# A change to a kernel

A Trainium2 kernel in raw Bass. Each change is traced through the code before it is run; then its result is given, and at the end why.

## The inputs

From the reference program:

~~~python
D_MODEL = 1024
BATCH = 1
SEQ = 256
DEPTH = 1
D_MIX = D_MODEL
HEAD_DIM = 64
D_ATTN = D_MIX // 2
N_Q_HEADS = D_ATTN // HEAD_DIM
N_KV_HEADS = 2
Q_PER_KV = N_Q_HEADS // N_KV_HEADS
WINDOW = 128
BLOCK = WINDOW
D_SSM = D_MIX - D_ATTN
SSM_GROUP = 16
N_SSM_GROUPS = D_SSM // SSM_GROUP
STATE = 64
D_KV = N_KV_HEADS * HEAD_DIM
D_IN = D_ATTN + 2 * D_KV + D_SSM
D_FF = ((8 * D_MODEL // 3 + 127) // 128) * 128
N_MOD = 9
EPS = 1e-6
DEPTH_2 = 2
RMS_EPS = 1e-6
D_FF_2 = 2816
MACARON_WEIGHT = 0.5
N_EVEN = (DEPTH_2 + 1) // 2
N_ODD = DEPTH_2 // 2
POOL_WIDTH = D_MODEL // 2
POOL_GROUPS = 4
POOL_GROUP_DIM = POOL_WIDTH // POOL_GROUPS
POOL_WINDOWS = (2, 4, 8, 16)
HYENA_WIDTH = D_MODEL // 2
HYENA_ORDER = 2
HYENA_SHORT_CONV = 3
HYENA_POS_DIM = 33
HYENA_FILTER_HIDDEN = 64
HYENA_FAST_DECAY_PCT = 0.3
HYENA_SLOW_DECAY_PCT = 1.5
HYENA_DECAY_TARGET = 1e-2
EVEN_IN_WIDTH = POOL_WIDTH + (HYENA_ORDER + 1) * HYENA_WIDTH
EVEN_OUT_WIDTH = POOL_WIDTH + HYENA_WIDTH
def setup_inputs(seed=0):
    out = dict(first_inputs(seed))
    for name, value in second_inputs(seed + 1).items():
        if name != "x":
            out[name + "_2"] = value
    return out
def setup_inputs(seed=0):
    import zlib
    import numpy as np
    out = dict(_drawn_inputs(seed))
    spreads = {}
    factors = {'g_pre_ff1': 3.622,
     'g_post_ff1': 4.798,
     'ssm_a_re': 8.0,
     'ssm_log_step': 2.886,
     'ssm_b_re': 3.159,
     'ssm_b_im': 3.277,
     'ssm_c_re': 3.066,
     'ssm_c_im': 3.217,
     'ssm_b_glu': 8.0,
     'g_attn_out': 2.694,
     'g_ssm_out': 3.086,
     'g_pre_ff2': 3.872,
     'g_post_ff2': 5.959,
     'pool_scale_2': 3.084,
     'mla_q_norm_g_2': 8.0,
     'mla_kv_norm_g_2': 8.0}
    for name, (base, spread) in spreads.items():
        noise = np.random.default_rng([zlib.crc32(name.encode()), seed]).standard_normal(out[name].shape)
        drawn = base * np.exp(spread * noise) if base else spread * noise
        out[name] = __import__('jax').numpy.asarray(drawn.astype(out[name].dtype))
    for name, factor in factors.items():
        out[name] = (out[name] * factor).astype(out[name].dtype)
    return out
~~~

## The kernel

This version passes the check below. Parts that the changes do not touch are left out, as marked.

~~~python
import math
from contextlib import ExitStack
import numpy as np
import concourse.bass as bass
from concourse import mybir
F32 = mybir.dt.float32
F32R = mybir.dt.float32r
I32 = mybir.dt.int32
ALU = mybir.AluOpType
ACT = mybir.ActivationFunctionType
AX = mybir.AxisListType
P = 128
D = 1024
KT = D // P
SEQ = 256
# ... lines 16 to 35 left out
STAGES = [("ffn", 0), ("mix1", 0), ("ffn", 1), ("ffn", 2), ("mix2", 0), ("ffn", 3),
          ("ffn", 4), ("mix3", 0), ("ffn", 5)]
SIZE = {"ffn": FFN_PANELS, "mix1": MIX1_PANELS, "mix2": MIX2_PANELS, "mix3": MIX3_PANELS}
FIRST = {}
TOTAL = 0
for _s in STAGES:
    FIRST[_s] = TOTAL
# ... lines 43 to 45 left out
for _name, _n in (("c", 8), ("b_ada", 72), ("g_pre", 24), ("norm_g", 48), ("pool_scale", 4),
                  ("conv_b", 12), ("conv_w", 36), ("bias", 8), ("g_attn", 4), ("g_ssm", 4),
# ... lines 48 to 59 left out
def build_program(nc, panels, ada, cols, rows, sinks, ssm_mats, skip, tables, pool_mats, rope, near,
                  pool_w, decay, mlp_w, feats, x_in, out, spectrum, last_stage):
    ctx = ExitStack()
    with ctx:
# ... lines 64 to 71 left out
        h_hi = sb("h_hi", [P, KT, SEQ], F32R)
# ... lines 73 to 119 left out
        bank = [ctx.enter_context(nc.psum_tensor(f"bank{i}", [P, 512], F32)) for i in range(8)]
# ... lines 121 to 123 left out
        lo_ready = sem("lo_ready")
        panel_used = sem("panel_used")
# ... lines 126 to 139 left out
        def split_hi(act, g0, i=0):
            slot = g0 % RING
            act.wait_ge(raw_loaded[slot], 16 * (g0 // RING + 1) + 16 * i)
            if g0 >= RING:
                act.wait_ge(panel_used, g0 - (RING - 1) + RING * i)
            act.activation(w_hi[:, slot, :], raw[:, slot, :], ACT.Copy).then_inc(hi_ready, 1)
        def split_lo(dve, g0, i=0):
            slot = g0 % RING
            dve.wait_ge(hi_ready, g0 + 1 + RING * i)
            dve.tensor_tensor(w_lo[:, slot, :], raw[:, slot, :], w_hi[:, slot, :].bitcast(F32),
                              ALU.subtract).then_inc(lo_ready, 1)
        def act_panels(act, first, n):
            for g in range(first, min(first + n, TOTAL)):
                split_hi(act, g)
        def dve_panels(dve, first, n):
            for g in range(first, min(first + n, TOTAL)):
                split_lo(dve, g)
# ... lines 157 to 162 left out
        def channel_product(pe, out_ap, g0, i=0, k_tiles=KT, at=0, k0=0, used=True, norm=None):
# ... lines 164 to 172 left out
            if used:
                mm.then_inc(panel_used, 1)
# ... lines 175 to 180 left out
        def token_product(pe, g0, xh, xl, start, stop, i=0, result=True):
# ... lines 182 to 185 left out
                if stop and result and q < 3:
                    mm.then_inc(result_ready, 1)
            mm.then_inc(panel_used, 1)
        def last_two_products(pe, g0, x0, x1, ready, order):
            a, b, c, d = order
            pe.wait_ge(lo_ready, g0 + 1)
            for q in (a, b, c):
                token_quarter(pe, g0, q, *x0, False, False)
            pe.wait_ge(*ready)
            pe.wait_ge(lo_ready, g0 + 2)
            for q in (a, b):
                token_quarter(pe, g0 + 1, q, *x1, False, True).then_inc(result_ready, 1)
            token_quarter(pe, g0, d, *x0, False, False).then_inc(panel_used, 1)
            token_quarter(pe, g0 + 1, c, *x1, False, True).then_inc(result_ready, 1)
        def last_quarter(pe, at):
            kind, n = STAGES[at]
            x = (f_hi[:, 1, :], f_lo[:, 1, :]) if kind == "ffn" else (h_hi[:, 7, :], h_lo[:, 7, :])
            token_quarter(pe, FIRST[(kind, n)] + SIZE[kind] - 1, by_quarter(at)[3], *x, False,
                          True).then_inc(panel_used, 1)
        result_ready = sem("result_ready")
        square_done = sem("square_done")
        rstd_done = sem("rstd_done")
        diag_done = sem("diag_done")
        turned = sem("turned")
        h_hi_done = sem("h_hi_done")
        h_lo_done = sem("h_lo_done")
        x_done = sem("x_done")
        SS, RS, RSS, RRS = 0, 4, 6, 10
        MINUS_HALF = 60
        diag = sb("diag", [P, MT, P])
        rstd_row = region(0, SEQ)
        row_product = sem("row_product")
# ... lines 218 to 223 stand in the diff
        def by_quarter(at):
            return (0, 2, 1, 3) if plain(at + 1) and at >= PLAIN else (0, 1, 2, 3)
        def rows_before(n):
            return sum(plain(j) for j in range(n))
        def norm_scalars(n):
            if n in (0, 1, 2):
                return pre_scale[:, n, :], mods[:, 2 * n, :]
            at, _ = COLS["norm_g"]
            return C[:, at + (n - 3) * KT:at + (n - 2) * KT], None
        def mean_square(act, q, source, at):
            return act.activation(squares[:, q, :], source, ACT.Square, scale=D ** -0.5,
                                  accum_out=stat[:, at + q:at + q + 1])
        def quarter(q):
            return slice((q % 2) * 512, (q % 2) * 512 + 512)
        def norm_act_squares(act, n, lo=0, hi=4):
            if n == 0:
                act.wait_ge(x_loaded, 32)
            for i in range(lo, hi):
                q = by_quarter(n - 1)[i]
                if n:
                    act.wait_ge(x_done, 4 * (n - 1) + i + 1)
                mean_square(act, q, X[:, q // 2, quarter(q)], SS).then_inc(square_done, 1)
        def turned_out(n, k):
            b, half = (4 + k % 4, k // 4) if plain(n) else (4 + k // 2, k % 2)
            return bank[b][:, half * SEQ:(half + 1) * SEQ]
        def of_channel(n, k):
            return KT * n + (k if plain(n) else k | 1) + 1
        def norm_act_rest(act, n):
            sc, sh = norm_scalars(n)
            for k in range(KT):
                act.wait_ge(turned, of_channel(n, k))
                if sh is not None and k in BY_ACT:
                    act.activation(h32[:, k, :], turned_out(n, k), ACT.Identity, scale=sc[:, k:k + 1],
# ... lines 257 to 262 stand in the diff
            order(pool.tensor_scalar(rs, two[:, 0:1], two[:, 1:2], EPS, ALU.add, ALU.add))
            return pool.tensor_tensor(rs, rs, stat[:, MINUS_HALF:MINUS_HALF + 1], ALU.pow)
        def norm_act(act, n):
            if plain(n):
                norm_act_squares(act, n, 0, 2)
                norm_act_rest(act, n)
                norm_act_squares(act, n, 2, 4)
            else:
                norm_act_squares(act, n)
                if n < len(STAGES):
                    norm_act_rest(act, n)
        def row_act(act, n):
            act.wait_ge(row_product, rows_before(n) + 1)
            act.activation(rstd_row[:, :], row_bank(n)[:, 0:SEQ], ACT.Copy).then_inc(row_done, 1)
        def row_bank(n):
            return bank[3 if STAGES[n][0] == "ffn" else 6]
        def row_pe(pe, n):
            pe.wait_ge(diag_done, 2 * n + 2)
            for m in range(MT):
                mm = pe.matmul(row_bank(n)[:, m * P:(m + 1) * P], ones[:, :], diag[:, m, :], start=True,
                               stop=True)
            mm.then_inc(row_product, 1)
        def norm_pool(pool, n, order):
            for m in range(MT):
                pool.wait_ge(square_done, 4 * n + (3 + m if by_quarter(n - 1)[1] == 2 else 2 * m + 2))
                rstd_pool(pool, order, SS, RS, m).then_inc(rstd_done, 1)
        def diag_dve(dve, n):
            for m in range(MT):
                dve.wait_ge(rstd_done, 2 * n + m + 1)
                dve.tensor_scalar(diag[:, m, :], ident[:, :], stat[:, RS + m:RS + m + 1], None,
                                  ALU.mult).then_inc(diag_done, 1)
        def half_dve(dve, order):
            order(dve.tensor_scalar(stat[:, HALF_RS:HALF_RS + 2], stat[:, RS:RS + 2], 0.5, None, ALU.mult))
        def low_dve(dve, n, order, lo=0, hi=KT):
            sc, sh = norm_scalars(n)
            for k in range(lo, hi):
                dve.wait_ge(h_hi_done, of_channel(n, k))
                ps = turned_out(n, k)
                hi_part = h_hi[:, k, :].bitcast(F32)
                if sh is None:
                    ins = dve.scalar_tensor_tensor(out=h_lo[:, k, :], in0=ps, scalar=sc[:, k:k + 1],
                                                   in1=hi_part, op0=ALU.mult, op1=ALU.subtract)
                else:
                    if k not in BY_ACT:
                        order(dve.tensor_scalar(h32[:, k, :], ps, sc[:, k:k + 1], sh[:, k:k + 1],
# ... lines 308 to 313 stand in the diff
            tr = pe.transpose(turned_out(n, k)[:, m * P:(m + 1) * P], X[:, m, k * P:(k + 1) * P], ident[:, :])
            if m == MT - 1:
                tr.then_inc(turned, 1)
        def keep_busy(pe, to, times):
            for _ in range(times):
                pe.matmul(bank[to][:, 0:P], ones[:, :], ones[:, :], start=True, stop=True)
        def norm_turn_pe(pe, n):
            if n:
                keep_busy(pe, 7, 24)
            for k in range(KT):
                for m in range(MT):
                    if k == 0:
                        pe.wait_ge(diag_done, 2 * n + m + 1)
                    mm = pe.matmul(turned_out(n, k)[:, m * P:(m + 1) * P], X[:, m, k * P:(k + 1) * P],
                                   diag[:, m, :], start=True, stop=True)
                mm.then_inc(turned, 1)
        def norm_pe(pe, n, first):
            if plain(n):
                for m in range(MT):
                    pe.wait_ge(x_done, added(n, 0, m))
                    for k in range(4):
                        turn_pe(pe, n, k, m)
                if n - 1 >= PLAIN:
                    last_quarter(pe, n - 1)
                for k in range(4):
                    pe.wait_ge(h_lo_done, KT * n + k + 1)
                    first(k)
                    for m in range(MT):
                        pe.wait_ge(x_done, added(n, 1, m))
                        turn_pe(pe, n, 4 + k, m)
                for k in range(4, KT):
# ... lines 345 to 361 left out
        def gates_before(n):
            return FT * sum(plain(STAGES.index(("ffn", j))) for j in range(n))
# ... lines 364 to 371 left out
        def ffn_pe(pe, n):
            base, s0, at = FIRST[("ffn", n)], FT * n, STAGES.index(("ffn", n))
# ... lines 374 to 379 left out
            def first_up(k):
# ... lines 381 to 385 left out
                for g, out in ((base, gate_out(at, 0)), (base + 1, up_out(at, 0))):
                    mm = product3(pe, out, w_hi[:, g % RING, w], w_lo[:, g % RING, w], h_hi[:, k, :],
                                  h_lo[:, k, :], k == 0, k == KT - 1)
                    if k == KT - 1:
                        mm.then_inc(panel_used, 1)
# ... lines 391 to 432 left out
        def ffn_act(act, n, order):
            base, s0, at = FIRST[("ffn", n)], FT * n, STAGES.index(("ffn", n))
            def hidden(f, i=0):
# ... lines 436 to 439 left out
                else:
                    act.wait_ge(panel_used, base + (3 * f + 1 if f else 2) + RING * i)
# ... lines 442 to 445 left out
            def tiles(lo, hi):
                with act.Fori(lo, hi) as i:
                    for f in (2, 3):
                        for j in range(3):
                            split_hi(act, base + 3 * f + 2 + j, i)
                        hidden(f, i)
            act_panels(act, base + 3, 2)
# ... lines 453 to 457 left out
            act_panels(act, base + 5, 3)
# ... lines 459 to 474 left out
            elif n == 1:
                for f in range(2, FT - 2):
                    act_panels(act, base + 3 * f + 2, 3)
# ... lines 478 to 482 left out
            for f in (FT - 2, FT - 1):
                act_panels(act, base + 3 * f + 2, 3)
                hidden(f)
            act_panels(act, base + 3 * FT + 2, 1)
        def ffn_dve(dve, n, order):
            base, s0, at = FIRST[("ffn", n)], FT * n, STAGES.index(("ffn", n))
            def hidden(f, i=0, between=None):
                if plain(at):
                    if f == 0:
                        dve.wait_ge(row_done, rows_before(at) + 1)
                    dve.wait_ge(panel_used, base + (3 * f if f else 2) + RING * i)
# ... lines 494 to 500 left out
                dve.wait_ge(panel_used, base + (3 * f + 1 if f else 2) + RING * i)
# ... lines 502 to 508 left out
            def tiles(lo, hi, middle=False):
                with dve.Fori(lo, hi) as i:
                    for f in (2, 3):
                        for j in range(3):
                            split_lo(dve, base + 3 * f + 2 + j, i)
# ... lines 514 to 519 left out
            dve_panels(dve, base + 3, 2)
# ... lines 521 to 523 left out
            dve_panels(dve, base + 5, 3)
# ... lines 525 to 527 left out
            if n == 0:
# ... lines 529 to 531 left out
                for f in (2 * KT + 2, 2 * KT + 3):
                    dve_panels(dve, base + 3 * f + 2, 3)
# ... lines 534 to 536 left out
                for f in (FT - 2, FT - 1):
                    dve_panels(dve, base + 3 * f + 2, 3)
# ... lines 539 to 545 left out
                dve_panels(dve, base + 3 * FT + 2, 1)
                return
            elif n == 1:
                dve.wait_ge(acc_ready, 48)
                for f in range(2, FT - 2):
                    dve_panels(dve, base + 3 * f + 2, 3)
# ... lines 552 to 559 left out
            for f in (FT - 2, FT - 1):
                dve_panels(dve, base + 3 * f + 2, 3)
                hidden(f)
            dve_panels(dve, base + 3 * FT + 2, 1)
# ... lines 564 to 566 left out
        def last_panel(kind, n):
            return FIRST[(kind, n)] + SIZE[kind]
        def wait_result(eng, at, kind, n, q):
            i = by_quarter(at).index(q)
            if i < 3:
                eng.wait_ge(result_ready, 3 * at + i + 1)
            else:
                eng.wait_ge(panel_used, last_panel(kind, n))
# ... lines 575 to 677 left out
        def gate_pe(pe, r, part, banks, second_wait=None):
            pe.wait_ge(ada_used, (ADA_GATE_1, ADA_GATE_2, ADA_GATE_2 + KT)[r])
            for half, b in enumerate(banks):
                if half and second_wait:
                    pe.wait_ge(*second_wait)
                pe.matmul(bank[b][:, :], ones[:, :], part[:, half * 512:half * 512 + 512],
                          start=True, stop=True).then_inc(gate_sums, 1)
        def gate_dve(dve, r, banks, order):
            dve.wait_ge(gain_loaded, 16 * (r + 1))
            for half, b in enumerate(banks):
                dve.wait_ge(gate_sums, 2 * r + half + 1)
                row = row_of(r)[:, half * 512:half * 512 + 512]
# ... lines 690 to 723 left out
        def gate_2_pool(pool, order):
# ... lines 725 to 739 left out
            for o in range(2):
                f = filter_scale[:, 4 * o:4 * o + 4]
                pool.tensor_tensor(f, f, stat[:, MINUS_HALF:MINUS_HALF + 4], ALU.pow).then_inc(filter_scaled, 1)
# ... lines 743 to 809 left out
        def wide(ap, *shape):
            return ap.unsqueeze(2).to_broadcast([ap.shape[0], 16, shape[0]])
# ... lines 812 to 932 left out
        filter_scaled = sem("filter_scaled")
# ... lines 934 to 995 left out
        def piece_pe(pe, f):
            if f in LAYER_TILES:
                layer_pe(pe, LAYER_TILES.index(f))
            for o in range(2):
                if f in TAP_TILES[o]:
                    taps_pe(pe, o, TAP_TILES[o].index(f))
                if f in DFT_TILES[o]:
                    spectrum_rows_pe(pe, o, DFT_TILES[o].index(f))
# ... lines 1004 to 1035 left out
        def piece_dve(dve, order, f):
            if f in LAYER_TILES:
                layer_dve(dve, order, LAYER_TILES.index(f))
            for o in range(2):
                if f in TAP_TILES[o]:
                    taps_dve(dve, order, o, TAP_TILES[o].index(f))
# ... lines 1042 to 1079 left out
        def piece_first_act(act, f):
            for o in range(2):
                if f in DFT_TILES[o]:
                    spectrum_rows_act(act, o, DFT_TILES[o].index(f))
        def piece_act(act, order, f):
            if f in LAYER_TILES:
                layer = LAYER_TILES.index(f)
# ... lines 1087 to 1139 left out
        NEGMAX, SUMS, SINK, RDEN = range(4)
# ... lines 1141 to 1177 left out
        M1 = FIRST[("mix1", 0)]
# ... lines 1179 to 1251 left out
        def mix1_pe(pe):
            def first_channels(k):
# ... lines 1254 to 1258 left out
                if k == KT - 1:
                    mm.then_inc(panel_used, 1)
# ... lines 1261 to 1329 left out
        def by_query(row, half, wide=2):
            return row.rearrange("p (k j b) -> p k j b", k=2, b=wide)[:, :, 2 * half:2 * half + 2, :]
        def mix1_act(act, order):
            def project(j):
                split_hi(act, M1 + 3 + j)
                act.wait_ge(panel_used, M1 + j + 1)
# ... lines 1336 to 1341 left out
                else:
                    ins = act.activation(q_t[:, (5, 6, 8, 9).index(j), :], src, ACT.Copy, scale=HD ** -0.5)
# ... lines 1344 to 1348 left out
            def exps(half):
                act.wait_ge(sc_max, 3 * half + 3)
                sink = by_query(m1_small[:, SINK, :], half)
                order(act.activation(sink, sink, ACT.Exp))
                for n in range(4):
                    head = BY_QUERY[4 * half + n]
                    for b, c in ((0, slice(0, P)), (1, slice(P, 3 * P))):
                        i = 2 * head + b
                        act.activation(scores[:, head, c], scores[:, head, c], ACT.Exp,
                                       bias=m1_small[:, NEGMAX, i:i + 1],
# ... lines 1359 to 1397 left out
            act_panels(act, M1 + 13, 3)
# ... lines 1399 to 1402 left out
            for n in range(4):
                act.wait_ge(panel_used, M1 + 11 + n // 2)
                act.activation(gate_in[:, n, :], bank[6 + n // 2][:, (n % 2) * SEQ:(n % 2 + 1) * SEQ],
                               ACT.Sigmoid, bias=col("b_glu", n)).then_inc(sig_done, 1)
# ... lines 1407 to 1414 left out
            act_panels(act, M1 + 16, 2)
# ... lines 1416 to 1418 left out
            act_panels(act, M1 + 18, 2)
# ... lines 1420 to 1423 left out
            act_panels(act, M1 + 20, 3)
        def rot_of(part, b):
            return rot[:, part, 4 * b:4 * b + 4, :].rearrange("p q t -> p (q t)").unsqueeze(1).to_broadcast(
# ... lines 1427 to 1476 left out
        def mix1_dve(dve, order):
            def bias(i):
                head = BY_QUERY[i]
                dve.wait_ge(sc_product, i + 1)
                then(dve, dve.scalar_tensor_tensor(out=scores[:, head, :], in0=near_sb,
                                                   scalar=2.0 ** -(head + 1),
                                                   in1=bank[i % 2][:, 0:384], op0=ALU.mult,
                                                   op1=ALU.add), sc_biased, i + 1)
                order(dve.tensor_reduce(max3[:, head, :],
                                        scores[:, head, :].rearrange("p (b k) -> p b k", b=3),
                                        AX.X, ALU.max))
            def maxima(half):
                most = [by_query(max3.rearrange("p h c -> p c h")[:, c, :], half, 1)[:, :, :, 0] for c in range(3)]
                sink = by_query(sink_row, half, 1)[:, :, :, 0]
                mx, sx = by_query(m1_small[:, NEGMAX, :], half), by_query(m1_small[:, SINK, :], half)
# ... lines 1492 to 1496 left out
                dve.wait_ge(sc_max, 3 * half + 2)
                dve.tensor_scalar(mx, mx, -1.0, None, ALU.mult).then_inc(sc_max, 1)
            def attention_out():
# ... lines 1500 to 1505 left out
                for b in range(2):
                    r = rd[:, :, b].unsqueeze(2).to_broadcast([P, 8, HD])
# ... lines 1508 to 1510 left out
            for j in range(4):
                split_lo(dve, M1 + 3 + j)
# ... lines 1513 to 1515 left out
            split_lo(dve, M1 + 7)
            dve.wait_ge(rot_ready, 2)
            dve.wait_ge(near_loaded, 32)
            for s in range(4):
# ... lines 1520 to 1522 left out
                bias(2 * s)
                bias(2 * s + 1)
                if s < 2:
                    split_lo(dve, M1 + 8 + s)
            maxima(1)
            for j in range(10, 13):
                split_lo(dve, M1 + j)
# ... lines 1530 to 1536 left out
            for j in range(3):
                split_lo(dve, M1 + 13 + j)
# ... lines 1539 to 1552 left out
            dve_panels(dve, M1 + 16, 2)
# ... lines 1554 to 1563 left out
            dve_panels(dve, M1 + 18, 2)
# ... lines 1565 to 1567 left out
                dve.tensor_tensor(h_lo[:, r, :], h32[:, r, :], h_hi[:, r, :].bitcast(F32),
                                  ALU.subtract).then_inc(m_lo, 1)
            dve_panels(dve, M1 + 20, 3)
        forward = region(4096, 2, MT, SEQ)
        inverse = region(5120, 2, MT, SEQ)
        averages = region(6144, 4 * MT, SEQ)
        pool_ws = region(8192, 4, P)
        filters = region(8704, 8, 512)
        a_tok = region(12800, MT, 512)
        averaged = region(13824, 4, SEQ)
        conv = region(14848, 12, SEQ)
        z_tok = region(17920, MT, 512)
        product = region(18944, 4, 512)
        terms = region(20992, 4, 512)
        z_bias = region(23040, 4, SEQ)
        z_sum = region(24064, 2, SEQ)
        part = region(768, 2, SEQ)
        part_scaled = sem("part_scaled")
        m2_loaded = sem("m2_loaded")
        a_evac = sem("a_evac")
        conv_centre = sem("conv_centre")
        conv_done = sem("conv_done")
        averages_done = sem("averages_done")
        averages_evac = sem("averages_evac")
        grouped_done = sem("grouped_done")
        z_turned = sem("z_turned")
        z_evac = sem("z_evac")
        z_spectrum = sem("z_spectrum")
        spectra_product = sem("spectra_product")
        z_back = sem("z_back")
        z_biased = sem("z_biased")
        z_done = sem("z_done")
# ... lines 1600 to 1606 stand in the diff
            pool.dma_start(forward, pool_mats[4:6].rearrange("i p m t -> p i m t")).then_inc(m2_loaded, 16)
            pool.dma_start(inverse, pool_mats[6:8].rearrange("i p m t -> p i m t")).then_inc(m2_loaded, 16)
            pool.dma_start(averages.rearrange("p (i m) t -> p i m t", m=MT),
                           pool_mats[0:4].rearrange("i p m t -> p i m t")).then_inc(m2_loaded, 16)
            pool.dma_start(pool_ws, pool_w).then_inc(m2_loaded, 16)
# ... lines 1612 to 1634 stand in the diff
        def turn_z_pe(pe, o):
            for c in range(4):
                pe.wait_ge(*((z_done, c + 1) if o else (conv_done, c + 1)))
                for m in range(MT):
                    tr = pe.transpose(bank[2 + m][:, c * P:(c + 1) * P],
                                      conv[:, c, m * P:(m + 1) * P], ident[:, :])
                    if c == 3:
                        tr.then_inc(z_turned, 1)
        def mix2_pe(pe):
            def first_tokens(k):
                g, w = M2 + k // 2, slice(512 * (k % 2), 512 * (k % 2) + 512)
                pe.wait_ge(lo_ready, g + 1)
                for m in range(MT):
                    t = slice(m * P, (m + 1) * P)
                    mm = product3(pe, bank[m][:, :], w_hi[:, g % RING, w], w_lo[:, g % RING, w],
                                  h_hi[:, k, t], h_lo[:, k, t], k == 0, k == KT - 1, weights_move=True)
                if k % 2:
                    mm.then_inc(panel_used, 1)
            norm_pe(pe, 4, first_tokens)
            def parts(lo, hi):
                for j in range(lo, hi):
                    if j >= 2:
                        pe.wait_ge(part_scaled, j - 1)
                    channel_product(pe, bank[4 + j % 2][:, 0:SEQ], M2 + 4 + j)
            parts(0, 4)
            pe.wait_ge(m2_loaded, 16 * 5)
            pe.wait_ge(a_evac, 2)
            for g in range(4):
                for m in range(MT):
                    mm = pe.matmul(bank[6 + g // 2][:, (g % 2) * SEQ:(g % 2 + 1) * SEQ],
                                   a_tok[:, m, g * P:(g + 1) * P], averages[:, MT * g + m, :],
                                   start=m == 0, stop=m == MT - 1)
                if g % 2:
                    mm.then_inc(averages_done, 1)
            parts(4, 6)
            turn_z_pe(pe, 0)
            parts(6, 8)
            for g in range(4):
                if g % 2 == 0:
                    pe.wait_ge(averages_evac, g // 2 + 1)
                mm = pe.matmul(bank[6 + g // 2][:, (g % 2) * SEQ:(g % 2 + 1) * SEQ], pool_ws[:, g, :],
# ... lines 1676 to 1687 stand in the diff
                pe.wait_ge(m2_lo, k // 2 + 1 if k < 4 else k - 1)
                token_product(pe, M2 + 16 + k, h_hi[:, k, :], h_lo[:, k, :], k == 0, False)
            pe.wait_ge(m2_lo, 5)
            last_two_products(pe, M2 + 22, (h_hi[:, 6, :], h_lo[:, 6, :]), (h_hi[:, 7, :], h_lo[:, 7, :]),
                              (m2_lo, 6), by_quarter(4))
        def mix2_act(act, order):
            def centre(j):
                act.wait_ge(part_scaled, j + 1)
                tile = (j + 8) % 12
                act.activation(conv[:, j, :], part[:, j % 2, :], ACT.Identity,
                               scale=col("conv_w", 12 + tile),
                               bias=col("conv_b", tile)).then_inc(conv_centre, 1)
            def evac_z(n):
                for m in range(MT):
                    act.wait_ge(z_turned, n + m + 1)
                    act.activation(z_tok[:, m, :], bank[2 + m][:, :], ACT.Copy).then_inc(z_evac, 1)
            def high(lo, hi):
                r = slice(lo, hi)
                act.activation(h_hi[:, r, :], h32[:, r, :], ACT.Copy).then_inc(m2_hi, 1)
            def bias(o):
                for c in range(4):
# ... lines 1709 to 1715 stand in the diff
                act.wait_ge(rstd_done, 2 * 4 + m + 1)
# ... lines 1717 to 1723 stand in the diff
                        act.wait_ge(averages_done, b + 1)
                        act.activation(averaged[:, 2 * b:2 * b + 2, :].rearrange("p g t -> p (g t)"),
                                       bank[6 + b][:, :], ACT.Copy).then_inc(averages_evac, 1)
                if j == 6:
# ... lines 1728 to 1744 stand in the diff
                high(k, k + 1)
            act_panels(act, M2 + 26, 1)
        def mix2_dve(dve, order):
            def scale_part(j):
                dve.wait_ge(panel_used, M2 + 5 + j)
                dve.tensor_tensor(part[:, j % 2, :], bank[4 + j % 2][:, 0:SEQ], rstd_row[:, :],
                                  ALU.mult).then_inc(part_scaled, 1)
            def taps_of(j):
                dve.wait_ge(conv_centre, j + 1)
                tile = (j + 8) % 12
                src, dst = part[:, j % 2, :], conv[:, j, :]
                order(dve.scalar_tensor_tensor(out=dst[:, 1:SEQ], in0=src[:, 0:SEQ - 1],
                                               scalar=col("conv_w", tile), in1=dst[:, 1:SEQ],
                                               op0=ALU.mult, op1=ALU.add))
                then(dve, dve.scalar_tensor_tensor(out=dst[:, 0:SEQ - 1], in0=src[:, 1:SEQ],
# ... lines 1760 to 1770 stand in the diff
                then(dve, dve.tensor_tensor(product[:, 2 * f + 1, :], terms[:, 1, :], terms[:, 2, :],
                                            ALU.add), spectra_product, 4 * o + 2 * f + 2)
# ... lines 1773 to 1779 stand in the diff
                                            z_sum[:, c % 2, :], conv[:, 4 + 4 * o + c, :],
                                            ALU.mult), z_done, 4 * o + c + 1)
            def low(n, lo, hi):
                dve.wait_ge(m2_hi, n)
# ... lines 1784 to 1790 stand in the diff
                split_lo(dve, M2 + 7 + j)
# ... lines 1792 to 1810 stand in the diff
                gate(1, c)
                low(2 + c, 3 + c, 4 + c)
            low(6, 7, 8)
            dve_panels(dve, M2 + 26, 1)
        SCALE = 96 ** -0.5
        q_rows = region(4096, MLA_HEADS, SEQ)
        k_rows = region(8192, MLA_HEADS, SEQ)
        values = region(12288, MT, D)
        probs = region(14336, 2, 512)
        probs_by_key = region(15360, 2, 512)
        attended = region(16384, MT, D)
        rope_t = region(18432, 2, SEQ)
        kv_scaled = region(18944, SEQ)
        kv_latent = region(19200, SEQ)
        latent_sq = region(19712, 3, SEQ)
        k_turn = region(20992, 2, SEQ)
        latent_rms_diag = region(21504, MT, P)
        soft = region(23552, 4, 2 * MLA_HEADS)
        MAX3, NEG3, SUM3, REC3 = range(4)
        Q_BANKS = (4, 5, 6, 7, 0, 2, 4, 5)
        K_BANKS = (6, 7, 1, 3)
        ROPE = slice(64, 128)
        NOPE = slice(0, 64)
        rstd_squared = stat[:, 12:14]
        q_scale = stat[:, 14:16]
        rope_loaded = sem("rope_loaded")
        latent_squares = sem("latent_squares")
        latent_sums = sem("latent_sums")
        latent_diag = sem("latent_diag")
        latent_rows = sem("latent_rows")
        latent_done = sem("latent_done")
# ... lines 1842 to 1859 left out
        M3 = FIRST[("mix3", 0)]
# ... lines 1861 to 1865 left out
        def mix3_pool(pool):
# ... lines 1867 to 1870 left out
            pool.dma_start(k_rows[ROPE, :, :], k_turn[ROPE, 0, :].unsqueeze(1).to_broadcast(
# ... lines 1872 to 1874 left out
        def mix3_pe(pe):
            def first_latents(k):
# ... lines 1877 to 1879 left out
                for j in range(2):
# ... lines 1881 to 1883 left out
                    if k == KT - 1:
                        mm.then_inc(panel_used, 1)
# ... lines 1886 to 1891 left out
            def q_pair(p):
# ... lines 1893 to 1903 left out
                mm.then_inc(panel_used if p % 2 else heads_product, 1)
# ... lines 1905 to 1996 left out
            out_quarter(3).then_inc(panel_used, 1)
# ... lines 1998 to 2008 left out
        def wait_q_pair(eng, p):
            if p % 2:
                eng.wait_ge(panel_used, M3 + 5 + p // 2)
            else:
                eng.wait_ge(heads_product, p // 2 + 1)
        def wait_keys(eng, b):
            if b < 3:
                eng.wait_ge(heads_product, b + 5)
            else:
                eng.wait_ge(panel_used, M3 + 9)
        TURNED_BANKS = (0, 2, 4, 5)
        def mix3_act(act, order):
# ... lines 2021 to 2032 left out
            act_panels(act, M3 + 3, 3)
            act.wait_ge(panel_used, M3 + 2)
# ... lines 2035 to 2039 left out
            act_panels(act, M3 + 6, 1)
            act.wait_ge(panel_used, M3 + 3)
            square(1, bank[2][:, 0:SEQ])
            q_hi(1, bank[2][:, 0:SEQ])
            act_panels(act, M3 + 7, 1)
            q_nope(0)
            q_nope(1)
            act_panels(act, M3 + 8, 1)
# ... lines 2048 to 2051 left out
            act_panels(act, M3 + 9, 2)
            q_nope(4)
            q_nope(5)
            act_panels(act, M3 + 11, 1)
# ... lines 2056 to 2061 left out
            for h in range(MLA_HEADS):
# ... lines 2063 to 2065 left out
                for m in range(MT):
                    i = 2 * h + m
                    act.activation(probs[:, h % 2, SEQ * m:SEQ * m + SEQ],
                                   bank[4 + h % 2][:, SEQ * m:SEQ * m + SEQ], ACT.Exp,
                                   scale=q_scale[:, m:m + 1], bias=soft[:, NEG3, i:i + 1],
                                   accum_out=soft[:, SUM3, i:i + 1]).then_inc(soft_exp, 1)
                if h == 1:
                    act.wait_ge(panel_used, M3 + 10)
                    for half in range(2):
                        act.activation(values[:, 0, 512 * half:512 * half + 512], bank[half][:, :],
                                       ACT.Copy).then_inc(heads_act, 1)
                if h in (1, 3, 5, 7):
                    split_hi(act, M3 + 12 + h // 2)
# ... lines 2079 to 2082 left out
            act_panels(act, M3 + 16, 5)
        def mix3_dve(dve, order):
# ... lines 2085 to 2093 left out
            def q_rope(p):
                wait_q_pair(dve, p)
                dve.tensor_tensor(q_rows[ROPE, 2 * p:2 * p + 2, :], pair_of(Q_BANKS[p])[ROPE, :, :],
                                  rope_t[ROPE, 0, :].unsqueeze(1).to_broadcast([64, 2, SEQ]),
                                  ALU.mult).then_inc(q_rope_read, 1)
            dve_panels(dve, M3 + 3, 3)
            order(dve.tensor_tensor(rstd_squared, stat[:, RS:RS + 2], stat[:, RS:RS + 2], ALU.mult))
            q_lo(0, bank[0][:, 0:SEQ])
            dve_panels(dve, M3 + 6, 1)
# ... lines 2103 to 2107 left out
            dve.wait_ge(panel_used, M3 + 4)
# ... lines 2109 to 2117 left out
            dve_panels(dve, M3 + 7, 1)
# ... lines 2119 to 2126 left out
            dve_panels(dve, M3 + 8, 1)
# ... lines 2128 to 2130 left out
            dve_panels(dve, M3 + 9, 1)
# ... lines 2132 to 2136 left out
            dve_panels(dve, M3 + 10, 1)
# ... lines 2138 to 2148 left out
            def reciprocals(half):
                dve.wait_ge(soft_exp, MLA_HEADS * (half + 1))
                r = slice(MLA_HEADS * half, MLA_HEADS * (half + 1))
                order(dve.reciprocal(soft[:, REC3, r], soft[:, SUM3, r]))
            def divide(half, m):
                rec = soft[:, REC3, :].rearrange("p (h m) -> p h m", m=MT)
                dve.tensor_tensor(
                    attended[:, m, 512 * half:512 * half + 512].rearrange("p (h d) -> p h d", d=64),
                    bank[2 * m + half][:, :].rearrange("p (h d) -> p h d", d=64),
                    rec[:, 8 * half:8 * half + 8, m].unsqueeze(2).to_broadcast([P, 8, 64]),
# ... lines 2159 to 2165 left out
            def split_half(g0, half):
                slot, w = g0 % RING, slice(512 * half, 512 * half + 512)
# ... lines 2168 to 2170 left out
                if half:
                    ins.then_inc(lo_ready, 1)
            for h in range(MLA_HEADS):
# ... lines 2174 to 2180 left out
                if h == 0:
                    split_lo(dve, M3 + 11)
                if h == 1:
                    dve.wait_ge(panel_used, M3 + 10)
                    for half in range(2):
                        dve.tensor_copy(values[:, 1, 512 * half:512 * half + 512],
                                        bank[2 + half][:, :]).then_inc(heads_dve, 1)
# ... lines 2188 to 2207 left out
            dve_panels(dve, M3 + 16, 5)
        stages = STAGES[:last_stage]
# ... lines 2210 to 2216 left out
        def _(sp):
# ... lines 2218 to 2234 left out
            with sp.Fori(0, KT) as i:
                for half, chunks in enumerate(((0, 1), (2, 3, 4))):
                    for j in range(3):
                        load_panel(8 + 3 * half + j, i)
# ... lines 2239 to 2286 left out
        def _(act):
# ... lines 2288 to 2291 left out
            act_panels(act, 0, 3)
            act.wait_ge(mods_done, 1)
            norm_act_rest(act, 0)
            for at, (kind, n) in enumerate(stages):
# ... lines 2296 to 2299 left out
                elif kind == "mix2":
# ... lines 2301 to 2307 left out
        def _(dve):
# ... lines 2309 to 2316 left out
            dve_panels(dve, 0, 3)
            ada_first_dve(dve, order)
            low_dve(dve, 0, order)
            for at, (kind, n) in enumerate(stages):
# ... lines 2321 to 2324 left out
                elif kind == "mix2":
# ... lines 2326 to 2337 left out
        def _(pe):
# ... lines 2339 to 2341 left out
            for at, (kind, n) in enumerate(stages):
# ... lines 2343 to 2346 left out
                elif kind == "mix2":
# ... lines 2348 to 2351 left out
def stream_of_panels(a):
# ... lines 2353 to 2357 left out
    def ffn(gate, up, down):
        g, u, d = columns(gate), columns(up), down.reshape(FT, P, D)
        order = [g[0], u[0]]
# ... lines 2361 to 2369 left out
    def mix2():
# ... lines 2371 to 2389 left out
    parts = []
    for kind, n in STAGES:
        parts += [feed[n]] if kind == "ffn" else {"mix1": mix1, "mix2": mix2, "mix3": mix3}[kind]()
    return np.concatenate(parts)
BY_QUADRANT = [4 * (i % 4) + i // 4 for i in range(STATE_TILES)]
def small_columns(a):
# ... lines 2396 to 2403 left out
    parts = [("c", cut(a["c"])), ("b_ada", cut(a["b_ada"])),
# ... lines 2405 to 2407 left out
             ("bias", cut(a["hyena_bias_2"])), ("g_attn", cut(a["g_attn_out"])),
# ... lines 2409 to 2416 left out
    for (name, v), (key, (_, n)) in zip(parts, COLS.items()):
        assert name == key and v.shape == (P, n), (name, v.shape, n)
    return np.concatenate([v for _, v in parts], 1)
# ... lines 2420 to 2474 left out
def kernel(last_stage=len(STAGES), **inputs):
# ... lines 2476 to 2486 left out
~~~

## The check

Each version is built for the chip and then run in the instruction-level simulator with its race detector on. The run must end, and the outputs must be finite and agree with the reference within bounds. A version can fail by a data race, a semaphore race, a deadlock, NaN or inf, wrong values, a read of memory that it has not written, or a refusal by the build. The simulator fills memory that was never written with NaN and refuses most reads of bytes that still belong to an earlier tile. The race detector takes semaphore waits and drains, with what follows from them, as order. Queue order serves between TensorE's matmuls and transposes, except in the row-tile case below; on another engine it does not order a compute instruction's write after an earlier compute instruction's read, whatever the distance. It also counts as data races, when nothing orders them, two engines on one PSUM bank and 32-partition quadrant, reads included; two matmuls from different row tiles of one tiling mode into one bank and quadrant; and two Pool instructions in which different Q7 cores both read or both write the same 16 partitions, the cores being counted from each operand's start partition. A wait on an engine's compute instruction covers its earlier compute instructions. Most reads of SBUF or PSUM bytes last written under another tensor's name are refused, padding included.

## Change 1, to the kernel above

~~~diff
--- before.py
+++ after.py
@@ -218,6 +218,7 @@
         row_done = sem("row_done")
         HALF_RS = 14
         PLAIN = 3
+        INTO_MIX2 = STAGES.index(("mix2", 0))
         BY_ACT = (2, 4, 6)
         def plain(n):
             return PLAIN <= n < len(STAGES)
@@ -257,6 +258,8 @@
                                    bias=sh[:, k:k + 1])
                 act.activation(h_hi[:, k, :], turned_out(n, k), ACT.Identity, scale=sc[:, k:k + 1],
                                bias=0.0 if sh is None else sh[:, k:k + 1]).then_inc(h_hi_done, 1)
+                if n == INTO_MIX2 and k == 4:
+                    split_hi(act, FIRST[("mix2", 0)] + 3)
         def rstd_pool(pool, order, squares_at, rstd_at, m):
             two = stat[:, squares_at + 2 * m:squares_at + 2 * m + 2]
             rs = stat[:, rstd_at + m:rstd_at + m + 1]
@@ -308,6 +311,8 @@
                                                 ALU.mult, ALU.add))
                     ins = dve.tensor_tensor(h_lo[:, k, :], h32[:, k, :], hi_part, ALU.subtract)
                 ins.then_inc(h_lo_done, 1)
+                if n == INTO_MIX2 and k == 5:
+                    split_lo(dve, FIRST[("mix2", 0)] + 3)
         def added(n, half, m):
             return 4 * (n - 1) + by_quarter(n - 1).index(2 * m + half) + 1
         def turn_pe(pe, n, k, m):
@@ -1600,7 +1605,10 @@
         m2_evac = sem("m2_evac")
         m2_hi = sem("m2_hi")
         m2_lo = sem("m2_lo")
-        BACK_BANKS = (6, 7, 4, 5)
+        FORWARD_BANKS = ((0, 1, 2, 3), (6, 7, 4, 5))
+        def back_out(o, c):
+            b, half = ((6, 7, 4, 5)[c], 0) if o else (6 + c % 2, c // 2)
+            return bank[b][:, half * SEQ:(half + 1) * SEQ]
         M2 = FIRST[("mix2", 0)]
         def mix2_loads(pool):
             pool.wait_ge(x_done, 12)
@@ -1612,23 +1620,23 @@
             pool.wait_ge(spectrum_stored, 32)
             pool.dma_start(filters.rearrange("p (o q) c -> p o q c", o=2),
                            spectrum.rearrange("o p q c -> p o q c")).then_inc(m2_loaded, 16)
-        def forward_pe(pe, first_bank, o):
+        def forward_pe(pe, o):
             pe.wait_ge(z_evac, MT * (o + 1))
             for f in range(2):
+                if o and f:
+                    pe.wait_ge(part_scaled, 12)
                 for s in range(2):
                     for m in range(MT):
-                        mm = pe.matmul(bank[first_bank + 2 * f + s][:, :],
+                        mm = pe.matmul(bank[FORWARD_BANKS[o][2 * f + s]][:, :],
                                        forward[:, s, m, f * P:(f + 1) * P], z_tok[:, m, :],
                                        start=m == 0, stop=m == MT - 1)
                     mm.then_inc(z_spectrum, 1)
         def inverse_pe(pe, o):
             pe.wait_ge(spectra_product, 4 * o + 4)
             for c in range(4):
-                if o == 0 and c == 2:
-                    pe.wait_ge(conv_done, 12)
                 for f in range(2):
                     for s in range(2):
-                        mm = pe.matmul(bank[BACK_BANKS[c]][:, 0:SEQ],
+                        mm = pe.matmul(back_out(o, c),
                                        product[:, 2 * f + s, c * P:(c + 1) * P], inverse[:, s, f, :],
                                        start=f + s == 0, stop=f + s == 2)
                 mm.then_inc(z_back, 1)
@@ -1676,12 +1684,14 @@
                                averaged[:, g, :], start=True, stop=True)
                 if g % 2:
                     mm.then_inc(grouped_done, 1)
-            forward_pe(pe, 0, 0)
-            parts(8, 12)
+            forward_pe(pe, 0)
+            parts(8, 10)
             pe.wait_ge(m2_evac, 4)
             inverse_pe(pe, 0)
+            parts(10, 11)
             turn_z_pe(pe, 1)
-            forward_pe(pe, 4, 1)
+            parts(11, 12)
+            forward_pe(pe, 1)
             for k in range(6):
                 if k == 4:
                     inverse_pe(pe, 1)
@@ -1709,7 +1719,7 @@
                     act.wait_ge(*((z_done, c + 1) if o else (conv_done, c + 1)))
                     act.activation(z_bias[:, c, :], conv[:, c, :], ACT.Copy,
                                    scale=col("bias", 4 * o + c)).then_inc(z_biased, 1)
-            act_panels(act, M2 + 3, 4)
+            act_panels(act, M2 + 4, 3)
             row_act(act, 4)
             act.wait_ge(panel_used, M2 + 4)
             for m in range(MT):
@@ -1717,7 +1727,12 @@
                 act.activation(a_tok[:, m, :], bank[m][:, :], ACT.Copy,
                                scale=stat[:, RS + m:RS + m + 1]).then_inc(a_evac, 1)
             for j in range(12):
-                split_hi(act, M2 + 7 + j)
+                if j < 11:
+                    split_hi(act, M2 + 7 + j)
+                if j == 10:
+                    split_hi(act, M2 + 18)
+                if j == 11:
+                    evac_z(2)
                 centre(j)
                 if j == 4:
                     for b in range(2):
@@ -1728,17 +1743,17 @@
                     evac_z(0)
                 if j == 8:
                     bias(0)
-                if j == 9:
+                if j == 7:
                     for g in range(4):
                         act.wait_ge(grouped_done, g // 2 + 1)
                         act.activation(h32[:, g, :], bank[6 + g // 2][:, (g % 2) * SEQ:(g % 2 + 1) * SEQ],
                                        ACT.Copy, scale=col("pool_scale", g)).then_inc(m2_evac, 1)
+                if j == 9:
+                    for b in range(2):
+                        act.wait_ge(m2_evac, 2 * b + 2)
+                        high(2 * b, 2 * b + 2)
+            bias(1)
             act_panels(act, M2 + 19, 3)
-            for b in range(2):
-                act.wait_ge(m2_evac, 2 * b + 2)
-                high(2 * b, 2 * b + 2)
-            evac_z(2)
-            bias(1)
             act_panels(act, M2 + 22, 4)
             for k in range(4, KT):
                 act.wait_ge(z_done, k + 1)
@@ -1760,11 +1775,11 @@
                                                    scalar=col("conv_w", 24 + tile),
                                                    in1=dst[:, 0:SEQ - 1], op0=ALU.mult, op1=ALU.add),
                      conv_done, j + 1)
-            def multiply(o, first_bank, f):
+            def multiply(o, f):
                 k = filters[:, 4 * o + 2 * f:4 * o + 2 * f + 2, :]
                 for s in range(2):
                     dve.wait_ge(z_spectrum, 4 * o + 2 * f + s + 1)
-                    z = bank[first_bank + 2 * f + s][:, :].unsqueeze(1).to_broadcast([P, 2, 512])
+                    z = bank[FORWARD_BANKS[o][2 * f + s]][:, :].unsqueeze(1).to_broadcast([P, 2, 512])
                     order(dve.tensor_tensor(terms[:, 2 * s:2 * s + 2, :], k, z, ALU.mult))
                 dve.tensor_tensor(product[:, 2 * f, :], terms[:, 0, :], terms[:, 3, :],
                                   ALU.subtract).then_inc(spectra_product, 1)
@@ -1773,7 +1788,7 @@
             def gate(o, c):
                 dve.wait_ge(z_back, 4 * o + c + 1)
                 dve.wait_ge(z_biased, 4 * o + c + 1)
-                order(dve.scalar_tensor_tensor(out=z_sum[:, c % 2, :], in0=bank[BACK_BANKS[c]][:, 0:SEQ],
+                order(dve.scalar_tensor_tensor(out=z_sum[:, c % 2, :], in0=back_out(o, c),
                                                scalar=filter_scale[:, 4 * o + c:4 * o + c + 1],
                                                in1=z_bias[:, c, :], op0=ALU.mult, op1=ALU.add))
                 then(dve, dve.tensor_tensor(h32[:, 4 + c, :] if o else conv[:, c, :],
@@ -1784,7 +1799,7 @@
                 r = slice(lo, hi)
                 dve.tensor_tensor(h_lo[:, r, :], h32[:, r, :], h_hi[:, r, :].bitcast(F32),
                                   ALU.subtract).then_inc(m2_lo, 1)
-            dve_panels(dve, M2 + 3, 4)
+            dve_panels(dve, M2 + 4, 3)
             dve.wait_ge(row_done, rows_before(4) + 1)
             for j in range(8):
                 scale_part(j)
@@ -1792,19 +1807,20 @@
                 taps_of(j)
             dve.wait_ge(m2_loaded, 16 * 5)
             for f in range(2):
-                multiply(0, 0, f)
-                for j in (8 + 2 * f, 9 + 2 * f):
-                    scale_part(j)
-                    split_lo(dve, M2 + 7 + j)
-                    taps_of(j)
-            dve.wait_ge(filter_scaled, 2)
-            for c in range(4):
-                gate(0, c)
+                multiply(0, f)
+            for j in range(8, 12):
+                if j == 10:
+                    dve.wait_ge(filter_scaled, 2)
+                    for c in range(4):
+                        gate(0, c)
+                        if c in (1, 2):
+                            low(c, 2 * c - 2, 2 * c)
+                scale_part(j)
+                split_lo(dve, M2 + 7 + j)
+                taps_of(j)
             dve_panels(dve, M2 + 19, 3)
-            low(1, 0, 2)
-            low(2, 2, 4)
             for f in range(2):
-                multiply(1, 4, f)
+                multiply(1, f)
             dve_panels(dve, M2 + 22, 4)
             gate(1, 0)
             for c in range(1, 4):
~~~

### Trace

1. Hunks in order.
 - `INTO_MIX2` = 4.
 - `norm_act_rest` splits panel M2+3 after k == 4.
 - `low_dve` splits the same panel after k == 5.
 - `back_out(0, c)` gives banks 6, 7, 6, 7 with halves 0, 0, 1, 1; `back_out(1, c)` gives banks 6, 7, 4, 5.
 - `FORWARD_BANKS` are 0-3, then 6, 7, 4, 5; `forward_pe` gains a wait on `part_scaled` 12.
 - `inverse_pe` loses its wait on `conv_done` 12.
 - PE order: parts 8-9, inverse 0, part 10, turn 1, part 11, forward 1.
 - ACT: panels start at M2+4, M2+18 is split at j == 10, `evac_z(2)` moves to j == 11, the pool evacuation to j == 7, `high` to j == 9, and `bias(1)` comes before panel M2+19.
 - DVE: both `multiply(0, f)` come first, then parts 8-11, with gates 0-3 and two `low` calls before `scale_part(10)`.

2. Does the early split of M2+3 hang or clobber a slot? The loops that advance six panels per `RING * i` give RING = 6. `split_hi` waits for `panel_used` M2-2, which means panel M2-3 has been used; that lies before the ffn's last two products. ACT increments `hi_ready` at k = 4, DVE waits for M2+4 of it after k = 5, and PE first needs that panel at k = 6 through `pe.wait_ge(lo_ready, g + 1)`. The order is M2+2, M2+3, M2+4 on both engines, so the counts hold.

3. Panel counts in the ACT loop. j = 0 splits M2+7 and waits for `panel_used` M2+2. j = 10 splits M2+17 (waits M2+12, part 7) and M2+18 (waits M2+13, part 8). j = 11 splits nothing. DVE at j = 11 runs `split_lo(M2+18)`, whose hi half was made at j = 10. Both then go on with M2+19, so no panel is skipped or doubled.

4. Is there a cycle around parts 8-11?
 - `forward_pe(0)` needs `z_evac` 2, from ACT j = 6.
 - `multiply(0, 1)` ends with `spectra_product` 4. `inverse_pe(0)` also needs `m2_evac` 4, from ACT j = 7, which needs `grouped_done` 2; PE issues that before forward 0.
 - Part 8 waits for `part_scaled` 7, part 9 for 8, part 10 for 9 and part 11 for 10.
 - DVE scales 8 and 9, then gates. The gates need `z_biased` 1-4 from ACT j = 8, whose `centre(8)` needs `part_scaled` 9.
 - `low(1)` and `low(2)` need `m2_hi` 2, from ACT j = 9, whose `centre(9)` needs `part_scaled` 10.
 - Turn 1 needs `z_done` 4, `evac_z(2)` needs `z_turned` 4, and part 11 needs no ACT work that comes after that evacuation.
 Every wait has an earlier source, so no deadlock appears.

5. Forward 1 writes banks 6, 7 and then 4, 5. The readers of 6 and 7 are the gates of order 0, covered by `z_done` 4, which turn 1 waited for. The readers of 4 and 5 are `scale_part(10)` and `scale_part(11)`, covered by `pe.wait_ge(part_scaled, 12)`. Turn 1 overwrites banks 2 and 3 after `multiply(0, 1)` read them, again behind `z_done`. These hold.

6. Inverse 0 now puts two channels in one bank. Is PE's write for c = 2 ordered after DVE's read of c = 0? PE writes bank 6, columns 0-255, increments `z_back` to 1, writes bank 7 (`z_back` 2), then writes bank 6, columns 256-511, with no wait between. DVE's gate(0, 0) runs after `dve.wait_ge(z_back, 4 * o + c + 1)` = 1 and `z_biased` 1, and reads bank 6 through `in0=back_out(o, c)`. Nothing makes that read wait for `z_back` 3, and nothing makes PE wait for `z_done` 1. The Trainium skill's PSUM page says collisions are counted per bank and quadrant, disjoint columns included. Gate(0, 1) on bank 7 against c = 3 has the same gap. Previously the four banks were distinct. This is an unordered pair on one bank.

7. Does the accumulation itself survive sharing a bank? The group for c = 0 is complete before c = 2's `start` clears the written-bits, and cleared bits leave data in place. The values survive; only the ordering is faulty.

8. `high` at ACT j = 9 writes `h_hi[:, 0:4, :]`. Who still reads it? The body of `channel_product` is left out, but its signature takes no activation operand, and mix2's parts project the normalised channels that `first_tokens` reads from `h_hi` and `h_lo`. Parts 10 and 11 would therefore read `h_hi` and `h_lo`. ACT's write follows `part_scaled` 10 and `m2_evac`, neither of which covers part 10, since PE issues that after inverse 0. Formerly `high` came after `centre(11)`, behind `part_scaled` 12. Part 10 is thus unordered against ACT's write.

9. The DVE side of the same move: `low(1, 0, 2)` after gate(0, 1) writes `h_lo[:, 0:2, :]` before `scale_part(10)`, while part 10 may be reading it. Part 11 stands behind `z_done` 4, and gate(0, 3) follows both `low` calls, so part 11 would read the pooled output as its input on every schedule. That would also give wrong values, later than the races.

10. Remaining places. `h32[:, g]` at j = 7 is written after the norm's readers and read only by `high` and `low`. `bias(1)` before M2+19 needs `z_done` 4, through `(z_done, c + 1)`, and rewrites `z_bias` after the gates of order 0 that read it. `z_tok` is rewritten after `z_turned` 3, which follows forward 0. These close.

11. Weighing: the bank 6/7 pair in inverse 0 rests wholly on printed lines, and the `h_hi` overwrite during part 10 is a second unordered pair. Both come before part 11's bad operand can reach an output. The forecast is a data race, reported around inverse 0 or part 10 of mix2, with wrong values behind it.

Verdict before the run: it fails with a data race (chance of passing: 3 in 100).

### Result

The version failed with a data race.

~~~text
RaceCondition: Single-core race (core 0)
READ(h_hi) without proper synchronization with prior op WRITE(h_hi) which is Activation instruction #626, but this READ is only synchronized with Activation instructions through #617.
Prior Instruction I-2027 : ACT Activation wait:S[m2_evac]>=2 out=[dt.float32r@h_hi_set:[[2048, 128], [1, 512]]] in=[dt.float32@arena_set+2048:[[26112, 128], [1, 512]], 0, 1, 0] func=ActivationFunctionType.Copy  update:S[m2_hi]++1
Current Instruction I-9051 :  PE Matmult wait:S[lo_ready]>=233 out=[dt.float32@bank4_set:[[512, 128], [1, 256]]] in=[dt.float32r@h_hi_set:[[2048, 128], [1, 256]], dt.float32r@w_hi_set+4096:[[6144, 128], [1, 128]]] start_tensor_calc=True stop_tensor_calc=False tile_size=(128, 128) tile_position=(0, 0) 
~~~

## Trying a fix

Steps 8 and 9 found it: bank4 and lo_ready 233 (M2 = 218) mark part 10, whose `h_hi` the first `high` (m2_evac 2) has overwritten. Both writers must follow part 11. Step 6's shared-bank gap, unreported, is mended too: gates wait for both channels of their bank.

~~~diff
--- before.py
+++ after.py
@@ -1749,5 +1749,5 @@
                         act.activation(h32[:, g, :], bank[6 + g // 2][:, (g % 2) * SEQ:(g % 2 + 1) * SEQ],
                                        ACT.Copy, scale=col("pool_scale", g)).then_inc(m2_evac, 1)
-                if j == 9:
+                if j == 11:
                     for b in range(2):
                         act.wait_ge(m2_evac, 2 * b + 2)
@@ -1787,5 +1787,5 @@
                                             ALU.add), spectra_product, 4 * o + 2 * f + 2)
             def gate(o, c):
-                dve.wait_ge(z_back, 4 * o + c + 1)
+                dve.wait_ge(z_back, 4 * o + (c if o else c | 2) + 1)
                 dve.wait_ge(z_biased, 4 * o + c + 1)
                 order(dve.scalar_tensor_tensor(out=z_sum[:, c % 2, :], in0=back_out(o, c),
@@ -1814,9 +1814,9 @@
                     for c in range(4):
                         gate(0, c)
-                        if c in (1, 2):
-                            low(c, 2 * c - 2, 2 * c)
                 scale_part(j)
                 split_lo(dve, M2 + 7 + j)
                 taps_of(j)
+            for c in (1, 2):
+                low(c, 2 * c - 2, 2 * c)
             dve_panels(dve, M2 + 19, 3)
             for f in range(2):
~~~

`high` now follows `centre(11)`, which waits for `part_scaled` 12, and `low` follows `scale_part(11)`, which waits for part 11's `panel_used`; both operands are then free. Gates of order 0 wait for `z_back` 3 or 4, and inverse 0 needs no gate, so no cycle arises. The increments of `m2_hi` and `m2_lo` keep their order. The risk left is another unordered pair in the reordered code or in left-out lines. Chance of passing: 85 in 100.

The patched version passed the check.

In the passing run the race detector found no unordered access to `h_hi` or `h_lo`; the patched version was not run on a chip. The patch cures the fault. It gives up the early place of `high` and `low`, and the overlap of gates 0 and 1 of order 0 with the inverse products up to their bank's second channel. The `c | 2` wait was not run alone, so its need is shown by the code, not by a run.

## Why change 1 failed

The rule is the check's: only waits and drains, with what follows from them, order ACT's and DVE's writes against PE's reads. Before the change, `part_scaled` 12 stood ahead of both writers and implied that part 11 was finished. A chip would be harmed too: its engines run independently, so part 10 may read pooled data, and by the code's waits part 11 always would.

The trace in hindsight. The forecast of a data race was right. Step 8 decided it; that parts read `h_hi` rested there on a left-out body, and the message confirms it. Step 11 put the bank 6/7 pair first, but the message names `h_hi`. Step 6's pair is a second fault by the code, which no run reported: `back_out(0, 0)` and `back_out(0, 2)` share bank 6. The patched version closes it by making order 0's gates wait for `z_back` 3 or 4. Step 9's wrong values in part 11, never reached by a run, are gone too. The pass also agrees with step 4 on deadlock, for the waits that remain.

To carry over. When an overwrite of a matmul operand moves earlier, find the last product that reads that operand and check that a wait on that product's completion, or on a later step that implies it, covers the write; a wait tied to an earlier product's result does not.
